# A change to a kernel

A Trainium2 kernel in Tile for eight cores. Each change is traced through the code before it is run; then its result is given, and at the end why.

## The inputs

From the reference program:

~~~python
D_MODEL = 2048
BATCH = 1
SEQ = 256
DEPTH = 1
MEM_LEN = 256
D_MIX = D_MODEL
POOL_WIDTH = D_MIX // 4
POOL_WINDOWS = (2, 4, 8, 16)
POOL_GROUPS = len(POOL_WINDOWS)
POOL_GROUP_DIM = POOL_WIDTH // POOL_GROUPS
MLA_V_DIM = 128
MLA_HEADS = (D_MIX // 2) // MLA_V_DIM
MLA_NOPE_DIM = 128
MLA_ROPE_DIM = 64
MLA_QK_DIM = MLA_NOPE_DIM + MLA_ROPE_DIM
Q_LORA_RANK = 512
KV_LORA_RANK = 256
X_HEADS = 4
X_WIDTH = D_MIX // 4
X_HEAD_DIM = X_WIDTH // X_HEADS
D_FF = 5632
CONV_WIDTH = 3
ROPE_THETA = 10000.0
NORM_EPS = 1e-6
Q_BLOCK = 128
IN_COLS = POOL_WIDTH + Q_LORA_RANK + KV_LORA_RANK + MLA_ROPE_DIM + X_WIDTH
IN_SPLITS = (
    POOL_WIDTH,
    POOL_WIDTH + Q_LORA_RANK,
    POOL_WIDTH + Q_LORA_RANK + KV_LORA_RANK,
    POOL_WIDTH + Q_LORA_RANK + KV_LORA_RANK + MLA_ROPE_DIM,
)
kernel_name = "hybrid_pool_mla_memxattn_convglu"
_drawn_inputs = setup_float32
def setup_float32(seed: int = 0) -> dict:
    key = jax.random.key(0)
    ks = jax.random.split(key, 24)
    f32 = jnp.float32
    L = DEPTH
    def nrm(k, shape, scale):
        return jax.random.normal(k, shape, f32) * scale
    def gain(k, n):
        return 1.0 + 0.02 * jax.random.normal(k, (L, n), f32)
    return {
        "x": nrm(ks[0], (BATCH, SEQ, D_MODEL), 1.0),
        "mem": nrm(ks[1], (BATCH, MEM_LEN, D_MODEL), 1.0),
        "g_mix": gain(ks[2], D_MODEL),
        "w_in": nrm(ks[3], (L, D_MODEL, IN_COLS), D_MODEL ** -0.5),
        "g_q_lat": gain(ks[4], Q_LORA_RANK),
        "w_q_up": nrm(ks[5], (L, Q_LORA_RANK, MLA_HEADS * MLA_QK_DIM), Q_LORA_RANK ** -0.5),
        "g_kv_lat": gain(ks[6], KV_LORA_RANK),
        "w_kv_up": nrm(ks[7], (L, KV_LORA_RANK, MLA_HEADS * (MLA_NOPE_DIM + MLA_V_DIM)), KV_LORA_RANK ** -0.5),
        "g_q_mla": gain(ks[8], MLA_QK_DIM),
        "g_k_mla": gain(ks[9], MLA_QK_DIM),
        "w_pool": nrm(ks[10], (L, POOL_GROUPS, POOL_GROUP_DIM, POOL_GROUP_DIM), POOL_GROUP_DIM ** -0.5),
        "pool_scale": 1.0 + 0.1 * jax.random.normal(ks[11], (L, POOL_WIDTH), f32),
        "g_mem": gain(ks[12], D_MODEL),
        "w_mem_kv": nrm(ks[13], (L, D_MODEL, 2 * X_WIDTH), D_MODEL ** -0.5),
        "g_q_x": gain(ks[14], X_HEAD_DIM),
        "g_k_x": gain(ks[15], X_HEAD_DIM),
        "w_o": nrm(ks[16], (L, D_MIX, D_MODEL), D_MIX ** -0.5),
        "g_ffn": gain(ks[17], D_MODEL),
        "w_gate": nrm(ks[18], (L, D_MODEL, D_FF), D_MODEL ** -0.5),
        "w_up": nrm(ks[19], (L, D_MODEL, D_FF), D_MODEL ** -0.5),
        "conv_w": nrm(ks[20], (L, CONV_WIDTH, D_FF), CONV_WIDTH ** -0.5),
        "conv_b": nrm(ks[21], (L, D_FF), 0.01),
        "w_down": nrm(ks[22], (L, D_FF, D_MODEL), D_FF ** -0.5),
    }
def setup_float32(seed=0):
    import zlib
    import numpy as np
    out = dict(_drawn_inputs(seed))
    spreads = {}
    factors = {'g_mix': 5.477,
     'g_q_lat': 8.0,
     'g_kv_lat': 8.0,
     'g_q_mla': 8.0,
     'g_k_mla': 8.0,
     'g_mem': 8.0,
     'g_q_x': 8.0,
     'g_k_x': 8.0,
     'g_ffn': 4.067,
     'conv_b': 26.708}
    for name, (base, spread) in spreads.items():
        noise = np.random.default_rng([zlib.crc32(name.encode()), seed]).standard_normal(out[name].shape)
        drawn = base * np.exp(spread * noise) if base else spread * noise
        out[name] = __import__('jax').numpy.asarray(drawn.astype(out[name].dtype))
    for name, factor in factors.items():
        out[name] = (out[name] * factor).astype(out[name].dtype)
    return out
def setup_inputs():
    return {k: jnp.asarray(v).astype(jnp.bfloat16) for k, v in setup_float32(0).items()}
~~~

## The kernel

This version passes the check below.

~~~python
import contextlib
import math
import numpy as np
import ml_dtypes
import concourse.bass as bass
from concourse import mybir
ACT = mybir.ActivationFunctionType
ALU = mybir.AluOpType
AX = mybir.AxisListType
BF = mybir.dt.bfloat16
F32 = mybir.dt.float32
F16 = mybir.dt.float16
EPS = 1e-6
ET = mybir.EngineType
GROUPS = [list(range(8))]
def input_shard_spec():
    a = ("core_a", "core_b", "hbm")
    return {
        "w_in": (None, None, a),
        "w_q_up": (None, None, a),
        "w_kv_up": (None, None, a),
        "w_pool": (None, ("core_a", "core_b"), None, "hbm"),
        "pool_scale": (None, a),
        "w_mem_kv": (None, None, a),
        "w_o": (None, None, a),
        "g_ffn": (None, a),
        "w_gate": (None, None, a),
        "w_up": (None, None, a),
        "conv_w": (None, None, a),
        "conv_b": (None, a),
        "w_down": (None, None, a),
    }
def _constants():
    bf = ml_dtypes.bfloat16
    tok = np.arange(256)
    band = np.zeros((4, 256, 256), np.float64)
    for g, w in enumerate((2, 4, 8, 16)):
        for t in range(256):
            lo = max(0, t - w + 1)
            band[g, lo : t + 1, t] += 1.0 / min(t + 1, w)
            band[g, t, t] -= 1.0
    band = band.reshape(4, 2, 128, 256).transpose(0, 2, 1, 3)
    inv = 1.0 / (10000.0 ** (np.arange(32, dtype=np.float32) / 32))
    ang = tok[:, None].astype(np.float32) * inv[None, :].astype(np.float32)
    cos, sin = np.cos(ang), np.sin(ang)
    c64 = np.concatenate([cos, cos], 1)
    s64 = np.concatenate([sin, sin], 1)
    cst = np.concatenate([c64.T, s64.T], 0)
    nat = 16.0 * np.stack([c64, s64], 1).reshape(2, 128, 2, 64).transpose(1, 0, 2, 3)
    ident = np.eye(128)
    q = np.arange(128)
    mask = np.where(q[None, :] <= q[:, None], 0.0, -1e30)
    cb = np.concatenate([ident, mask], 1)
    iskey = np.array([1.0, 1.0, 0.0, 0.0]).reshape(4, 1, 1) * np.ones((4, 128, 1))
    flag = np.concatenate([iskey, 1.0 - iskey], 2).astype(np.float32)
    band = band.reshape(4, 128, 512)
    return (
        np.ascontiguousarray(band).astype(np.float16),
        np.ascontiguousarray(cst).astype(np.float16),
        np.ascontiguousarray(nat).astype(np.float16),
        np.ascontiguousarray(cb).astype(bf),
        flag,
    )
def kernel(tc, ins, outs):
    nc = tc.nc
    band_np, cst_np, nat_np, cb_np, flag_np = _constants()
    flag_d = nc.inline_tensor(flag_np, "flag_const")
    band_d = nc.inline_tensor(band_np, "band_const")
    cst_d = nc.inline_tensor(cst_np, "cst_const")
    nat_d = nc.inline_tensor(nat_np, "nat_const")
    cb_d = nc.inline_tensor(cb_np, "cb_const")
    I = {k: (v[0] if k not in ("w_pool",) else v[0, 0]) for k, v in ins.items()}
    out = outs[0][0]
    with tc.sbuf_pool(name="w", bufs=1) as W, tc.psum_pool(name="ps", bufs=1) as PS:
        nsm = [0]
        early = contextlib.ExitStack()
        EP = early.enter_context(tc.sbuf_pool(name="early", bufs=1))
        def T(shape, dt, name):
            return W.tile(shape, dt, name=name)
        def col(name=None):
            nsm[0] += 1
            return W.tile([128, 1], F32, name=name or f"col{nsm[0]}")
        nc.scalar.preload_act_table_set("natural_log_exp_and_others")
        nhalf = W.tile([128, 4], F32, name="nhalf")
        nc.gpsimd.memset(nhalf[:], -0.5)
        consts = {}
        def const(v):
            if v not in consts:
                consts[v] = W.tile([128, 1], F32, name=f"const{len(consts)}")
                nc.gpsimd.memset(consts[v][:], v)
            return consts[v][:]
        for v in (256.0 * EPS, EPS / 256.0, 0.5 * EPS):
            const(v)
        def rsqrt(dst, src, scale, bias):
            nsm[0] += 1
            ln = W.tile([128, src.shape[-1]], F32, name=f"ln{nsm[0]}")
            nc.scalar.activation(
                ln[:], src, ACT.Ln, scale=scale, bias=const(bias) if isinstance(bias, float) else bias
            )
            nc.scalar.activation(dst, ln[:], ACT.Exp, scale=-0.5)
            return ln
        def pst(name, dt=F32):
            return PS.tile([128, 512 if dt == F32 else 1024], dt, tag="t", bufs=3, name=name)
        def psb(name):
            return PS.tile([128, 512], F32, tag="b", bufs=4, name=name)[:, 0:256]
        x_n = EP.tile([128, 2, 2048], BF, name="x_n")
        m_n = EP.tile([128, 2, 2048], BF, name="m_n")
        w_in = EP.tile([128, 16, 232], BF, name="w_in_s")
        cb = T([128, 256], BF, "cb")
        ident = cb[:, 0:128]
        maskb = cb[:, 128:256]
        idh = T([128, 128], F16, "idh")
        gm2 = T([128, 2, 16], BF, "gm2")
        z = T([128, 2, 8, 232], F16, "z")
        z_mine = T([128, 2, 232], F16, "z_mine")
        mkv = T([128, 8, 256], F16, "mkv")
        mkv_mine = T([128, 2, 128], F16, "mkv_mine")
        yA = T([128, 8, 256], BF, "yA")
        yA_mine = T([128, 256], BF, "yA_mine")
        yB = T([128, 8, 256], BF, "yB")
        yB_mine = T([128, 256], BF, "yB_mine")
        hT = [T([128, 8, 256], BF, f"hT{j}") for j in range(2)]
        h_mine = [T([128, 256], BF, f"h_mine{j}") for j in range(2)]
        st = T([128, 8, 2], F32, "st")
        st_mine = T([128, 2], F32, "st_mine")
        aT = [T([128, 8, 256], BF, f"aT{i}") for i in range(5)]
        a_mine = [T([128, 256], BF, f"a_mine{i}") for i in range(6)]
        aT5 = T([128, 4, 256], BF, "aT5")
        oT = hT
        o_mine = [T([128, 256], BF, f"o_mine{t}") for t in range(2)]
        shared = [z, mkv, yA, yB, *hT, st, *aT, aT5]
        with tc.collective(
            replica_groups=GROUPS, shared_outs=[s[:] for s in shared], sems=16
        ) as cc, tc.manual_schedule(
            engines={ET.PE, ET.Activation, ET.DVE, ET.Pool, ET.SP}
        ):
            sem_it = iter(cc.sems)
            def send(dst, src, acquire, repeat="R p f -> S p R f", sizes=None):
                s = next(sem_it)
                inc = cc.remote_dma_broadcast_einops(dst, src, remote_sem=s, repeat=repeat, sizes=sizes)
                cc.wait_inc(s, inc, acquire=[acquire])
            def gate(dma, after):
                tc.add_manual_dep(
                    dma.ins, after.ins.name,
                    mybir.DependencyInfo(mybir.DependencyClass.Sync, mybir.DependencyReason.DATA),
                    reason="keep the DMA queues free for the exchange",
                )
            ld = nc.sync.dma_start
            stg = T([64, 128], BF, "stg")
            nc.gpsimd.memset(stg[:], 0.0)
            stg2 = T([32, 128], BF, "stg2")
            nc.gpsimd.memset(stg2[:], 0.0)
            ld(out=x_n[:, 0, :], in_=I["x"][0:128, :])
            ld(out=cb[:], in_=cb_d[:, :])
            ld(out=gm2[:, 0, :], in_=I["g_mix"].rearrange("(p k) -> p k", k=16))
            ld(out=x_n[:, 1, :], in_=I["x"][128:256, :])
            w_inv = I["w_in"].rearrange("(p k) c -> p k c", k=16)
            ld(out=w_in[:, 0:8, :], in_=w_inv[:, 0:8, :])
            ld(out=w_in[:, 8:16, :], in_=w_inv[:, 8:16, :])
            ld(out=gm2[:, 1, :], in_=I["g_mem"].rearrange("(p k) -> p k", k=16))
            w_mem = EP.tile([128, 16, 128], BF, name="w_mem")
            ld(out=w_mem[:], in_=I["w_mem_kv"].rearrange("(p k) c -> p k c", k=16))
            ld(out=m_n[:, 0, :], in_=I["mem"][0:128, :])
            gkl = T([128, 2], BF, "gkl")
            ld(out=gkl[:], in_=I["g_kv_lat"].rearrange("(p k) -> p k", k=2))
            wkv = T([128, 2, 256], BF, "wkv")
            ld(out=wkv[:], in_=I["w_kv_up"].rearrange("(p k) c -> p k c", k=2))
            pid_sp = nc.sync.partition_id()
            h_sp = pid_sp // 2
            flag = T([128, 2], F32, "flag")
            ld(out=flag[:], in_=flag_d[bass.ds(h_sp, 1), :, :].rearrange("o p c -> (o p) c"))
            ld(out=stg2[0:1, :], in_=ins["g_q_mla"][:, 0:128])
            ld(out=stg2[1:2, :], in_=ins["g_k_mla"][:, 0:128])
            ld(out=stg2[5:6, 0:64], in_=ins["g_q_mla"][:, 128:192])
            ld(out=stg2[5:6, 64:96], in_=ins["g_q_mla"][:, 160:192])
            ld(out=stg2[5:6, 96:128], in_=ins["g_q_mla"][:, 128:160])
            ld(out=stg2[4:5, 0:64], in_=ins["pool_scale"][:, :])
            ld(out=stg2[2:3, :], in_=ins["g_q_x"][:, :])
            ld(out=stg2[3:4, :], in_=ins["g_k_x"][:, :])
            pid_pe = nc.tensor.partition_id()
            h_pe = pid_pe // 2
            v_pe = h_pe * 256 + 1024 + (pid_pe % 2) * 64
            onesb = T([128, 1], BF, "onesb")
            nc.gpsimd.memset(onesb[:], 1.0)
            onesf = T([128, 128], F32, "onesf")
            nc.gpsimd.memset(onesf[:], 1.0)
            warm = T([128, 128], BF, "warm")
            nc.vector.memset(warm[:], 0.0)
            pw = PS.tile([128, 512], F32, name="pw")
            def fill(n):
                for _ in range(n):
                    nc.tensor.matmul(pw[:, 0:128], warm[:], warm[:], start=True, stop=True)
            fill(28)
            def transposed(xn, t, nm, gain=None):
                xT = EP.tile([128, 16, 128], BF if gain is None else F16, tag="xT", bufs=2, name=f"{nm}T{t}")
                for half in range(2):
                    ps = pst(f"{nm}tp{t}{half}", BF)
                    for k in range(8):
                        nc.tensor.transpose(ps[:, k * 128 : k * 128 + 128], xn[:, t, half * 8 + k :: 16], ident)
                    hk = slice(half * 8, half * 8 + 8)
                    src = ps.rearrange("p (k t) -> p k t", k=8)
                    if gain is not None:
                        nc.vector.tensor_tensor(
                            xT[:, hk, :], src, gain[:, hk].unsqueeze(2).broadcast_to([128, 8, 128]), ALU.mult
                        )
                    elif half == 0 or t == 0:
                        nc.vector.tensor_copy(xT[:, hk, :], src)
                    else:
                        nc.scalar.activation(xT[:, hk, :], src, ACT.Copy)
                return xT
            nc.vector.tensor_copy(idh[:], ident)
            idf = T([128, 128], F32, "idf")
            nc.vector.tensor_copy(idf[:], ident)
            xTs, rss = [], []
            for t in range(2):
                scr = EP.tile([128, 2048], BF, tag="scr", bufs=1, name=f"xscr{t}")
                ms = col()
                nc.scalar.activation(scr[:], x_n[:, t, :], ACT.Square, scale=16.0 / math.sqrt(2048.0), accum_out=ms[:])
                rs = col()
                rsqrt(rs[:], ms[:], 1.0, 256.0 * EPS)
                rss.append(rs)
                xTs.append(transposed(x_n, t, "x", gm2[:, 0, :]))
            evz = []
            for t in range(2):
                ps = psb(f"zps{t}")
                for k in range(16):
                    nc.tensor.matmul(ps[:, 0:232], xTs[t][:, k, :], w_in[:, k, :], start=(k == 0), stop=(k == 15))
                evz.append(nc.scalar.activation(z_mine[:, t, :], ps[:, 0:232], ACT.Copy, scale=rss[t][:]))
                send(z[:, t], z_mine[:, t, :], z[:, t])
            def ldz(out, in_):
                gate(ld(out=out, in_=in_), evz[1])
            wq = T([128, 4, 192], BF, "wq")
            nat = T([128, 2, 2, 64], F16, "nat")
            ldz(nat[:], nat_d[:, :, :, :])
            gkr = T([128, 64], BF, "gkr")
            ldz(gkr[:], ins["g_k_mla"][:, 128:192].broadcast_to([128, 64]))
            ldz(wq[:], I["w_q_up"].rearrange("(p k) c -> p k c", k=4))
            gql = T([128, 4], BF, "gql")
            ldz(gql[:], I["g_q_lat"].rearrange("(p k) -> p k", k=4))
            cst = T([128, 256], F16, "cst")
            ldz(cst[:], cst_d[:, :])
            ldz(m_n[:, 1, :], I["mem"][128:256, :])
            band = T([128, 512], F16, "band")
            ldz(band[:], band_d[bass.ds(h_sp, 1), :, :].rearrange("o p c -> (o p) c"))
            wpool = T([128, 64], BF, "wpool")
            ldz(wpool[:], I["w_pool"])
            ldz(stg[48:50, :], I["g_ffn"].rearrange("(j p) -> j p", p=128))
            cw = I["conv_w"].rearrange("j c -> (j c)")
            ldz(stg[0:33, 0:64], cw.rearrange("(r c) -> r c", c=64))
            ldz(stg[0:32, 64:128], cw[64:2112].rearrange("(r c) -> r c", c=64))
            ldz(stg[33:44, 0:64], I["conv_b"].rearrange("(r c) -> r c", c=64))
            ldz(stg[33:43, 64:128], I["conv_b"][64:704].rearrange("(r c) -> r c", c=64))
            xr = T([128, 2, 256], BF, "xr")
            ldz(xr[:], I["x"][:, bass.ds(pid_sp * 256, 256)].rearrange("(t p) c -> p t c", p=128))
            wgu = T([128, 16, 2, 704], BF, "wgu")
            guc = []
            for c0, c1, kk in ((0, 256, 8), (256, 704, 4)):
                for s, nm in ((0, "w_gate"), (1, "w_up")):
                    src = I[nm].rearrange("(k p) c -> p k c", p=128)
                    for k in range(0, 16, kk):
                        guc.append((wgu[:, k : k + kk, s, c0:c1], src[:, k : k + kk, c0:c1]))
            ldz(*guc[0])
            w_memg = EP.tile([128, 16, 128], F16, name="w_memg")
            for k in range(0, 16, 4):
                nc.vector.tensor_tensor(
                    w_memg[:, k : k + 4, :], w_mem[:, k : k + 4, :],
                    gm2[:, 1, k : k + 4].unsqueeze(2).broadcast_to([128, 4, 128]), ALU.mult,
                )
            mTs, mrs = [], []
            mps2 = PS.tile([128, 512], F32, tag="b", bufs=4, name="mps")
            mps = [mps2[:, 0:256], mps2[:, 256:512]]
            msm = T([128, 2], F32, "msm")
            rsm = T([128, 2], F32, "rsm")
            ms2 = col()
            def mem_sq(t):
                scr = EP.tile([128, 2048], BF, tag="scr", bufs=1, name=f"mscr{t}")
                a = 16.0 / math.sqrt(2048.0)
                ms = msm[:, t : t + 1]
                if t == 0:
                    nc.scalar.activation(scr[:], m_n[:, t, :], ACT.Square, scale=a, accum_out=ms)
                else:
                    nc.scalar.activation(scr[:, 0:1024], m_n[:, t, 0:1024], ACT.Square, scale=a, accum_out=ms)
                    nc.vector.scalar_tensor_tensor(
                        scr[:, 1024:2048], m_n[:, t, 1024:2048], a * a, m_n[:, t, 1024:2048], ALU.mult, ALU.mult, accum_out=ms2[:]
                    )
                    nc.vector.tensor_tensor(ms, ms, ms2[:], ALU.add)
            def mem_up(t):
                for k in range(16):
                    nc.tensor.matmul(mps[t][:, 0:128], mTs[t][:, k, :], w_memg[:, k, :], start=(k == 0), stop=(k == 15))
            def mem_norm():
                sk, rk, fk = (T([128, 2], F32, n) for n in ("sk", "rk", "fk"))
                for t in range(2):
                    kscr = W.tile([128, 128], BF, name=f"kscr{t}")
                    nc.scalar.activation(
                        kscr[:], mps[t][:, 0:128], ACT.Square, scale=rsm[:, t : t + 1], accum_out=sk[:, t : t + 1]
                    )
                rsqrt(rk[:], sk[:], 1.0 / 128.0, EPS / 256.0)
                nc.vector.tensor_scalar(fk[:], rk[:], flag[:, 0:1], flag[:, 1:2], ALU.mult, ALU.add)
                for t in range(2):
                    ev = nc.vector.tensor_scalar(
                        mkv_mine[:, t, :], mps[t][:, 0:128], rsm[:, t : t + 1], fk[:, t : t + 1], ALU.mult, ALU.mult
                    )
                return ev
            fill(10)
            mem_sq(0)
            mTs.append(transposed(m_n, 0, "m"))
            wkvs = T([128, 2, 256], F16, "wkvs")
            for k in range(2):
                nc.vector.tensor_scalar(wkvs[:, k, :], wkv[:, k, :], gkl[:, k : k + 1], None, ALU.mult)
            cg = T([128, 2, 2, 64], F32, "cg")
            nc.gpsimd.tensor_tensor(cg[:], nat[:], gkr[:].unsqueeze(1).unsqueeze(1).broadcast_to([128, 2, 2, 64]), ALU.mult)
            wqs = T([128, 4, 256], F16, "wqs")
            def q_weights():
                for k in range(4):
                    nc.vector.tensor_scalar(wqs[:, k, 0:192], wq[:, k, :], gql[:, k : k + 1], None, ALU.mult)
                nc.vector.tensor_scalar(wqs[:, :, 192:224], wqs[:, :, 160:192], -1.0, None, ALU.mult)
                nc.vector.tensor_copy(wqs[:, :, 224:256], wqs[:, :, 128:160])
            stT = T([128, 52], F32, "stT")
            gqk = col("gqk")
            ggx = col("ggx")
            csg = T([128, 256], F32, "csg")
            st2 = T([128, 8], F32, "st2")
            def vectors():
                pstg = pst("pstg2", BF)
                nc.tensor.transpose(pstg[:, 0:8], stg2[0:8, :], cb[0:8, 0:8])
                nc.vector.tensor_copy(st2[:], pstg[:, 0:8])
                nc.vector.tensor_scalar(gqk[:], st2[:, 0:1], st2[:, 1:2], 0.0625, ALU.mult, ALU.mult)
                nc.vector.tensor_tensor(ggx[:], st2[:, 2:3], st2[:, 3:4], ALU.mult)
            def rope_table():
                nc.vector.tensor_scalar(csg[:], cst[:], st2[:, 5:6], 0.0625, ALU.mult, ALU.mult)
            def vectors2():
                pstg = pst("pstg", BF)
                nc.tensor.transpose(pstg[:, 0:52], stg[0:52, :], cb[0:52, 0:52])
                nc.vector.tensor_copy(stT[:], pstg[:, 0:52])
            zf = z.rearrange("p t r c -> p t (r c)")
            qT = T([128, 2, 256], F16, "qT")
            kT = T([128, 2, 256], F16, "kT")
            v_s = T([128, 2, 128], F16, "v_s")
            S192 = 1.0 / math.sqrt(192.0)
            D = [dict() for _ in range(2)]
            def scr2(name):
                return W.tile([128, 512], BF, tag="scr2", bufs=4, name=name)
            latb = T([128, 6, 256], F16, "lat")
            pqd = {}
            def q_sq():
                sql = pqd["sql"] = T([128, 4, 256], BF, "sql")
                nc.vector.tensor_tensor(sql[:], latb[:, 2:6, :], latb[:, 2:6, :], ALU.mult)
            def mla_lat(t):
                d, zt = D[t], zf[:, t, :]
                ps = pst(f"ztp{t}", F16)
                for k in range(2):
                    nc.tensor.transpose(ps[:, k * 128 : k * 128 + 128], zt[:, 1024 + k : 1280 : 2], idh[:])
                for k in range(4):
                    nc.tensor.transpose(ps[:, 256 + k * 128 : 384 + k * 128], zt[:, 512 + k : 1024 : 4], idh[:])
                lat = latb[:, :, t * 128 : t * 128 + 128]
                nc.vector.tensor_copy(lat[:, 0:2, :], ps[:, 0:256].rearrange("p (k t) -> p k t", k=2))
                msk = col()
                nc.scalar.activation(scr2(f"sk{t}")[:, 0:256], zt[:, 1024:1280], ACT.Square, scale=1.0 / 16.0, accum_out=msk[:])
                nc.vector.tensor_copy(lat[:, 2:6, :], ps[:, 256:768].rearrange("p (k t) -> p k t", k=4))
                if t == 1:
                    q_sq()
                msr = col()
                nc.scalar.activation(scr2(f"sr{t}")[:, 0:64], zt[:, 1280:1344], ACT.Square, scale=16.0 * S192, accum_out=msr[:])
                d["skv"], d["ask"], a, d["rea"] = col(), col(), col(), col()
                ln = rsqrt(d["skv"][:], msk[:], 1.0, EPS / 256.0)
                nc.scalar.activation(d["ask"][:], ln[:], ACT.Exp, scale=0.5)
                nc.vector.tensor_scalar(a[:], msk[:], EPS / 256.0, None, ALU.add)
                nc.vector.tensor_scalar(d["rea"][:], msr[:], EPS, a[:], ALU.add, ALU.mult)
                kr = zt[:, 1280:1344]
                ta = T([128, 64], F32, f"ta{t}")
                tb = T([128, 64], F32, f"tb{t}")
                nc.gpsimd.tensor_tensor(ta[:], kr, cg[:, t, 0, :], ALU.mult)
                nc.gpsimd.tensor_tensor(tb[:], kr, cg[:, t, 1, :], ALU.mult)
                kro = d["kro"] = T([128, 64], F32, f"kro{t}")
                nc.gpsimd.tensor_tensor(kro[:, 0:32], ta[:, 0:32], tb[:, 32:64], ALU.subtract)
                nc.gpsimd.tensor_tensor(kro[:, 32:64], ta[:, 32:64], tb[:, 0:32], ALU.add)
                d["lat"] = lat
            def mla_up(t):
                d, zt, lat = D[t], zf[:, t, :], D[t]["lat"]
                pkv = d["pkv"] = psb(f"pkv{t}")
                for k in range(2):
                    nc.tensor.matmul(pkv, lat[:, k, :], wkvs[:, k, :], start=(k == 0), stop=(k == 1))
                n2 = col()
                nc.scalar.activation(scr2(f"sn{t}")[:, 0:128], pkv[:, 0:128], ACT.Square, scale=S192, accum_out=n2[:])
                d["rkn"] = col()
                rsqrt(d["rkn"][:], n2[:], 1.0, d["rea"][:])
            def mla_q():
                pq = pqd["pq"] = PS.tile([128, 2, 256], F32, tag="b", bufs=4, name="pq")
                for s in range(2):
                    for k in range(4):
                        nc.tensor.matmul(
                            pq[:, s, :], wqs[:, k, s * 128 : s * 128 + 128], latb[:, 2 + k, :],
                            start=(k == 0), stop=(k == 3),
                        )
                sq = pqd["sq"] = T([128, 2, 256], BF, "sq")
            def mla_qs():
                nc.scalar.activation(pqd["sq"][:], pqd["pq"][:], ACT.Square)
            def mla_k(t):
                d = D[t]
                rkn = d["rkn"]
                kn = T([128, 256], F16, f"kn{t}")
                nc.vector.tensor_scalar(kn[:, 0:128], d["pkv"][:, 0:128], rkn[:], None, ALU.mult)
                nc.vector.tensor_scalar(
                    kn[:, 128:256].rearrange("p (a b) -> p a b", a=2),
                    d["kro"][:].unsqueeze(1).broadcast_to([128, 2, 64]), rkn[:], d["ask"][:], ALU.mult, ALU.mult,
                )
                pk = pst(f"pk{t}", F16)
                for s in range(2):
                    nc.tensor.transpose(pk[:, s * 128 : s * 128 + 128], kn[:, s * 128 : s * 128 + 128], idh[:])
                d["pk"] = pk
            def mla_kt(t):
                nc.vector.tensor_copy(
                    kT[:, :, t * 128 : t * 128 + 128], D[t]["pk"][:, 0:256].rearrange("p (s t) -> p s t", s=2)
                )
            def mla_v(t):
                nc.scalar.activation(v_s[:, t, :], D[t]["pkv"][:, 128:256], ACT.Copy, scale=D[t]["skv"][:])
            def mla_qt():
                nc.scalar.activation(qT[:, 0, :], pqd["pq"][:, 0, :], ACT.Copy, scale=gqk[:])
                nc.vector.tensor_tensor(qT[:, 1, :], pqd["pq"][:, 1, :], csg[:], ALU.mult)
            rqm = T([128, 2], F32, "rqm")
            def mla_qk():
                pq, sq = pqd["pq"], pqd["sq"]
                pss = pst("pss")
                for t in range(2):
                    tk = slice(t * 128, t * 128 + 128)
                    nc.tensor.matmul(pss[:, t : t + 1], sq[:, 0, tk], onesb[:], start=True, stop=False)
                    nc.tensor.matmul(pss[:, t : t + 1], sq[0:64, 1, tk], onesb[0:64], start=False, stop=True)
                    for k in range(4):
                        nc.tensor.matmul(
                            pss[:, 2 + t : 3 + t], pqd["sql"][:, k, tk], onesb[:], start=(k == 0), stop=(k == 3)
                        )
                eq = T([128, 2], F32, "eq")
                nc.vector.tensor_scalar(
                    eq[:], pss[:, 2:4], 192.0 / 256.0 / 512.0 * EPS, 192.0 / 65536.0 * EPS * EPS, ALU.mult, ALU.add
                )
                ln = T([128, 2], F32, "lnq")
                for t in range(2):
                    nc.scalar.activation(
                        ln[:, t : t + 1], pss[:, t : t + 1], ACT.Ln, scale=1.0 / 256.0, bias=eq[:, t : t + 1]
                    )
                nc.scalar.activation(rqm[:], ln[:], ACT.Exp, scale=-0.5)
            def softmax(d, psc, rq, nk, nm):
                mx = col()
                nc.vector.reduce_max(mx[:], psc[:, 0:nk], AX.X)
                nb = col()
                nc.vector.tensor_scalar(nb[:], mx[:], rq, -1.0, ALU.mult, ALU.mult)
                d["pe"] = T([128, 256], F16, f"pe{nm}")
                d["sm"] = col()
                nc.scalar.activation(d["pe"][:, 0:nk], psc[:, 0:nk], ACT.Exp, bias=nb[:], scale=rq, accum_out=d["sm"][:])
            def probs(d, nk, nm):
                rc = col()
                nc.vector.reciprocal(rc[:], d["sm"][:])
                pn = T([128, 256], F16, f"pn{nm}")
                nc.vector.tensor_scalar(pn[:, 0:nk], d["pe"][:, 0:nk], rc[:], None, ALU.mult)
                pp = d["pp"] = pst(f"pp{nm}", F16)
                for s in range(nk // 128):
                    nc.tensor.transpose(pp[:, s * 128 : s * 128 + 128], pn[:, s * 128 : s * 128 + 128], idh[:])
            def mla_sc(t):
                d, tk = D[t], slice(t * 128, t * 128 + 128)
                nk = (t + 1) * 128
                psc = psb(f"psc{t}")
                nc.tensor.matmul(psc[:, 0:nk], qT[:, 0, tk], kT[:, 0, 0:nk], start=True, stop=False)
                nc.tensor.matmul(psc[:, 0:nk], qT[:, 1, tk], kT[:, 1, 0:nk], start=False, stop=False)
                nc.tensor.matmul(psc[:, tk], ident, maskb, start=False, stop=True)
                softmax(d, psc, rqm[:, t : t + 1], nk, str(t))
            def mla_pv(t):
                d, tk = D[t], slice(t * 128, t * 128 + 128)
                nk = (t + 1) * 128
                pT = T([128, 2, 128], F16, f"pT{t}")
                nc.vector.tensor_copy(pT[:, 0 : t + 1, :], d["pp"][:, 0:nk].rearrange("p (s t) -> p s t", t=128))
                py = psb(f"py{t}")
                for s in range(t + 1):
                    nc.tensor.matmul(py[:, 0:128], v_s[:, s, :], pT[:, s, :], start=(s == 0), stop=(s == t))
                return nc.scalar.activation(yB_mine[:, tk], py[:, 0:128], ACT.Copy)
            def pool_a():
                pd = psb("pd")
                for t in range(2):
                    nc.tensor.matmul(
                        pd, zf[:, t, bass.ds(h_pe * 128, 128)], band[:, t * 256 : t * 256 + 256], start=(t == 0), stop=(t == 1)
                    )
                dT = T([128, 256], BF, "dT")
                nc.scalar.activation(dT[:], pd, ACT.Copy)
                return dT
            def pool_b(dT):
                pyp = psb("pyp")
                nc.tensor.matmul(pyp[0:64, :], wpool[:], dT[:], start=True, stop=True)
                nc.vector.tensor_scalar(yA_mine[0:64, :], pyp[0:64, :], st2[0:64, 4:5], 16.0, ALU.mult, ALU.mult)
            mf = mkv.rearrange("p r c -> p (r c)")
            qx = T([128, 256], F16, "qx")
            rqx = T([128, 2], F32, "rqx")
            kx = T([128, 256], F16, "kx")
            pxT = T([128, 2, 256], F16, "pxT")
            M = [dict() for _ in range(2)]
            def mem_q():
                pqx = pst("pqx", F16)
                for t in range(2):
                    nc.tensor.transpose(
                        pqx[:, t * 128 : t * 128 + 128], zf[:, t, bass.ds(h_pe * 128 + 1344, 128)], idh[:]
                    )
                sqx = scr2("sqx")
                nc.scalar.activation(sqx[:, 0:256], pqx[:, 0:256], ACT.Square)
                nc.vector.tensor_scalar(qx[:], pqx[:, 0:256], ggx[:], None, ALU.mult)
                pqs = pst("pqs")
                for n in range(2):
                    nc.tensor.matmul(
                        pqs[:, n : n + 1], sqx[:, n * 128 : n * 128 + 128], onesb[:], start=True, stop=True
                    )
                rsqrt(rqx[:], pqs[:, 0:2], 1.0, 0.5 * EPS)
            def mem_k():
                pkx = pst("pkx", F16)
                for t in range(2):
                    nc.tensor.transpose(pkx[:, t * 128 : t * 128 + 128], mf[:, bass.ds(h_pe * 256 + t * 128, 128)], idh[:])
                nc.vector.tensor_copy(kx[:], pkx[:, 0:256])
            def mem_sc(t):
                psc = psb(f"pscx{t}")
                nc.tensor.matmul(psc, qx[:, t * 128 : t * 128 + 128], kx[:], start=True, stop=True)
                softmax(M[t], psc, rqx[:, t : t + 1], 256, f"x{t}")
            def mem_p(t):
                nc.vector.tensor_copy(
                    pxT[:, :, t * 128 : t * 128 + 128], M[t]["pp"][:, 0:256].rearrange("p (s t) -> p s t", s=2)
                )
            def mem_v():
                pym = psb("pym")
                for s in range(2):
                    nc.tensor.matmul(pym[0:64, :], mf[:, bass.ds(v_pe + s * 128, 64)], pxT[:, s, :], start=(s == 0), stop=(s == 1))
                return nc.scalar.activation(yA_mine[64:128, :], pym[0:64, :], ACT.Copy, scale=16.0)
            fill(10)
            mla_lat(0)
            fill(4)
            mla_up(0)
            mla_lat(1)
            fill(4)
            mla_up(1)
            vectors()
            mem_up(0)
            mla_k(0)
            q_weights()
            mla_q()
            mla_k(1)
            rope_table()
            mla_qs()
            mla_kt(0)
            mla_qt()
            mla_kt(1)
            mem_sq(1)
            fill(8)
            mla_qk()
            mTs.append(transposed(m_n, 1, "m"))
            mem_up(1)
            mla_sc(0)
            mla_sc(1)
            mem_q()
            rsqrt(rsm[:], msm[:], 1.0, 256.0 * EPS)
            evm = mem_norm()
            send(mkv[:], mkv_mine.rearrange("p t f -> p (t f)"), mkv[:])
            early.close()
            mla_v(0)
            mla_v(1)
            dT = pool_a()
            fill(4)
            probs(D[0], 128, "0")
            probs(D[1], 256, "1")
            fill(6)
            mla_pv(0)
            mem_k()
            evb = mla_pv(1)
            send(yB[:], yB_mine[:], yB[:])
            mem_sc(0)
            mem_sc(1)
            pool_b(dT)
            fill(14)
            probs(M[0], 256, "x0")
            mem_p(0)
            fill(8)
            probs(M[1], 256, "x1")
            mem_p(1)
            fill(7)
            eva = mem_v()
            send(yA[:], yA_mine[:], yA[:])
            fill(4)
            vectors2()
            nc.scalar.preload_act_table_set("silu_and_others")
            def ldm(out, in_, after=None):
                gate(ld(out=out, in_=in_), after or evm)
            woA = T([128, 8, 256], BF, "woA")
            woB = T([128, 8, 256], BF, "woB")
            ldm(woB[:], I["w_o"][512:1536].rearrange("(r p) c -> p r c", p=128))
            ldm(woA[0:64], I["w_o"][0:512].rearrange("(r p) c -> p r c", p=64))
            ldm(woA[64:128], I["w_o"][1536:2048].rearrange("(r p) c -> p r c", p=64))
            ldm(*guc[1])
            for g in guc[2:4]:
                ldm(*g, after=eva)
            late = contextlib.ExitStack()
            LP = late.enter_context(tc.sbuf_pool(name="late", bufs=1, reuse_waits="tile"))
            wd = LP.tile([128, 5, 8, 256], BF, name="wd")
            wd5 = LP.tile([128, 4, 256], BF, name="wd5")
            x2 = [T([128, 256], F32, f"x2_{j}") for j in range(2)]
            pst_ = pst("pstat")
            sqs, po = [], []
            for j in range(2):
                cj = slice(j * 128, j * 128 + 128)
                po.append(psb(f"po{j}"))
                for t in range(2):
                    nc.tensor.matmul(po[j][:, t * 128 : t * 128 + 128], xr[:, t, cj], ident, start=(t == 0), stop=False)
                for r in range(8):
                    nc.tensor.matmul(po[j], woB[:, r, cj], yB[:, r, :], start=False, stop=False)
            fill(8)
            for j in range(2):
                cj = slice(j * 128, j * 128 + 128)
                for r in range(8):
                    nc.tensor.matmul(po[j], woA[:, r, cj], yA[:, r, :], start=False, stop=(r == 7))
                nc.vector.tensor_scalar(h_mine[j][:], po[j], stT[:, 48 + j : 49 + j], None, ALU.mult)
                send(hT[j][:], h_mine[j][:], hT[j][:])
                sq = T([128, 256], BF, f"sqo{j}")
                nc.scalar.activation(sq[:], po[j], ACT.Square)
                sqs.append(sq)
            for t in range(2):
                for j in range(2):
                    nc.tensor.matmul(
                        pst_[:, t : t + 1], sqs[j][:, t * 128 : t * 128 + 128], onesb[:], start=(j == 0), stop=(j == 1)
                    )
            evh = nc.vector.tensor_copy(st_mine[:], pst_[:, 0:2])
            send(st[:], st_mine[:], st[:])
            for j in range(2):
                nc.scalar.activation(x2[j][:], po[j], ACT.Copy)
            for g in guc[4:]:
                ldm(*g, after=evh)
            wdv = I["w_down"].rearrange("(r f) c -> r f c", r=8)
            for i in range(5):
                ldm(wd[:, i], wdv[:, i * 128 : i * 128 + 128, :].rearrange("r p c -> p r c"), after=evh)
            for r in range(8):
                ldm(wd5[r * 16 : r * 16 + 16], wdv[r, 640:704, :].rearrange("(i p) c -> p i c", p=16), after=evh)
            rb = T([128, 256], F32, "rb")
            x2n = T([128, 2, 256], F32, "x2n")
            def ffn_norm():
                ss = T([128, 2], F32, "ss")
                nc.vector.tensor_reduce(ss[:], st.rearrange("p r t -> p t r"), AX.X, ALU.add)
                mf_ = T([128, 2], F32, "mf_")
                nc.vector.tensor_scalar(mf_[:], ss[:], 1.0 / 2048.0, EPS, ALU.mult, ALU.add)
                rf = T([128, 2], F32, "rf")
                nc.gpsimd.tensor_tensor(rf[:], mf_[:], nhalf[:, 0:2], ALU.pow)
                prb = pst("prb")
                for t in range(2):
                    dg = T([128, 128], F32, f"dg{t}")
                    nc.vector.tensor_scalar(dg[:], idf[:], rf[:, t : t + 1], None, ALU.mult)
                    nc.tensor.matmul(prb[:, t * 128 : t * 128 + 128], onesf[:], dg[:], start=True, stop=True)
                nc.vector.tensor_copy(rb[:], prb[:, 0:256])
            def residual():
                for t in range(2):
                    pr = pst(f"pr{t}")
                    for j in range(2):
                        nc.tensor.transpose(pr[:, j * 128 : j * 128 + 128], x2[j][:, t * 128 : t * 128 + 128], idf[:])
                    nc.vector.tensor_copy(x2n[:, t, :], pr[:, 0:256])
            fill(10)
            wl = LP.tile([128, 16, 128], BF, name="wl")
            korder = [(j, r) for j in range(2) for r in range(8)]
            for i in range(6):
                np_ = 128 if i < 5 else 64
                if i < 5:
                    pg = psb(f"pg{i}")
                    pu = psb(f"pu{i}")
                    for s, p_ in ((0, pg), (1, pu)):
                        for n, (j, r) in enumerate(korder):
                            nc.tensor.matmul(
                                p_[:], wgu[:, 2 * r + j, s, i * 128 : i * 128 + 128], hT[j][:, r, :],
                                start=(n == 0), stop=(n == 15),
                            )
                    if i == 0:
                        ffn_norm()
                    if i == 1:
                        residual()
                    if i == 2:
                        for s in range(2):
                            nc.vector.tensor_copy(wl[:, :, s * 64 : s * 64 + 64], wgu[:, :, s, 640:704])
                    pu_ap = pu[:]
                else:
                    pg = psb(f"pg{i}")
                    for n, (j, r) in enumerate(korder):
                        nc.tensor.matmul(
                            pg[:], wl[:, 2 * r + j, :], hT[j][:, r, :], start=(n == 0), stop=(n == 15)
                        )
                    u5 = T([64, 256], F32, "u5")
                    nc.scalar.activation(u5[:], pg[64:128, :], ACT.Copy)
                    pu_ap = u5[:]
                gs = T([128, 258], BF, f"gs{i}")
                nc.gpsimd.memset(gs[:, 0:2], 0.0)
                w_c = [stT[0:np_, 11 * j + 2 * i : 11 * j + 2 * i + 1] for j in range(3)]
                b_c = stT[0:np_, 33 + 2 * i : 34 + 2 * i]
                nc.vector.tensor_tensor(gs[0:np_, 2:258], pg[0:np_, :], rb[0:np_, :], ALU.mult)
                c1 = LP.tile([128, 256], F32, tag="c1", bufs=2, name=f"c1_{i}")
                nc.vector.tensor_scalar(c1[0:np_], gs[0:np_, 2:258], w_c[2], b_c, ALU.mult, ALU.add)
                c2 = LP.tile([128, 256], F32, tag="c2", bufs=2, name=f"c2_{i}")
                nc.vector.scalar_tensor_tensor(c2[0:np_], gs[0:np_, 1:257], w_c[1], c1[0:np_], ALU.mult, ALU.add)
                c3 = LP.tile([128, 256], F32, tag="c3", bufs=2, name=f"c3_{i}")
                nc.vector.scalar_tensor_tensor(c3[0:np_], gs[0:np_, 0:256], w_c[0], c2[0:np_], ALU.mult, ALU.add)
                sl = LP.tile([128, 256], BF, tag="sl", bufs=2, name=f"sl{i}")
                nc.scalar.activation(sl[0:np_], c3[0:np_], ACT.Silu)
                sr = LP.tile([128, 256], BF, tag="sr", bufs=2, name=f"sr{i}")
                nc.vector.tensor_tensor(sr[0:np_], pu_ap, rb[0:np_, :], ALU.mult)
                nc.vector.tensor_tensor(a_mine[i][0:np_, :], sl[0:np_], sr[0:np_], ALU.mult)
                if i < 5:
                    send(aT[i][:], a_mine[i][:], aT[i][:])
                else:
                    send(aT5[:], a_mine[i][0:64, :], aT5[:], "R (i p) f -> S (R p) i f", {"i": 4})
            pdn = [psb(f"pdn{t}") for t in range(2)]
            for t in range(2):
                tk = slice(t * 128, t * 128 + 128)
                for i in range(5):
                    for r in range(8):
                        nc.tensor.matmul(pdn[t], aT[i][:, r, tk], wd[:, i, r, :], start=(i == 0 and r == 0), stop=False)
                for i in range(4):
                    nc.tensor.matmul(pdn[t], aT5[:, i, tk], wd5[:, i, :], start=False, stop=(i == 3))
                nc.vector.tensor_tensor(o_mine[t][:], pdn[t], x2n[:, t, :], ALU.add)
                send(oT[t][:], o_mine[t][:], oT[t][:])
                nc.sync.dma_start(out=out[tk, :], in_=oT[t].rearrange("p r c -> p (r c)"))
            late.close()
~~~

## The check

Each version is built for the chip and then run in the instruction-level simulator with its race detector on. The run must end, and the outputs must be finite and agree with the reference within bounds. A version can fail by a data race, a semaphore race, a deadlock, NaN or inf, wrong values, a read of memory that it has not written, or a refusal by the build. The simulator fills memory that was never written with NaN and refuses most reads of bytes that still belong to an earlier tile. Tile gives a tile its slot at its first write; tiles of one tag take their slots in the order in which the code first writes them, while other ready work may be reordered; a deadlock over slots is found when the kernel is built.

## Change 1, to the kernel above

~~~diff
--- before.py
+++ after.py
@@ -191,22 +191,24 @@
                 for _ in range(n):
                     nc.tensor.matmul(pw[:, 0:128], warm[:], warm[:], start=True, stop=True)
             fill(28)
+            def transposed_half(xn, t, half, xT, nm, gain=None):
+                ps = pst(f"{nm}tp{t}{half}", BF)
+                for k in range(8):
+                    nc.tensor.transpose(ps[:, k * 128 : k * 128 + 128], xn[:, t, half * 8 + k :: 16], ident)
+                hk = slice(half * 8, half * 8 + 8)
+                src = ps.rearrange("p (k t) -> p k t", k=8)
+                if gain is not None:
+                    nc.vector.tensor_tensor(
+                        xT[:, hk, :], src, gain[:, hk].unsqueeze(2).broadcast_to([128, 8, 128]), ALU.mult
+                    )
+                else:
+                    nc.vector.tensor_copy(xT[:, hk, :], src)
+            def xT_tile(t, nm, dt=BF):
+                return EP.tile([128, 16, 128], dt, tag="xT", bufs=2, name=f"{nm}T{t}")
             def transposed(xn, t, nm, gain=None):
-                xT = EP.tile([128, 16, 128], BF if gain is None else F16, tag="xT", bufs=2, name=f"{nm}T{t}")
+                xT = xT_tile(t, nm, BF if gain is None else F16)
                 for half in range(2):
-                    ps = pst(f"{nm}tp{t}{half}", BF)
-                    for k in range(8):
-                        nc.tensor.transpose(ps[:, k * 128 : k * 128 + 128], xn[:, t, half * 8 + k :: 16], ident)
-                    hk = slice(half * 8, half * 8 + 8)
-                    src = ps.rearrange("p (k t) -> p k t", k=8)
-                    if gain is not None:
-                        nc.vector.tensor_tensor(
-                            xT[:, hk, :], src, gain[:, hk].unsqueeze(2).broadcast_to([128, 8, 128]), ALU.mult
-                        )
-                    elif half == 0 or t == 0:
-                        nc.vector.tensor_copy(xT[:, hk, :], src)
-                    else:
-                        nc.scalar.activation(xT[:, hk, :], src, ACT.Copy)
+                    transposed_half(xn, t, half, xT, nm, gain)
                 return xT
             nc.vector.tensor_copy(idh[:], ident)
             idf = T([128, 128], F32, "idf")
@@ -271,19 +273,12 @@
             mps = [mps2[:, 0:256], mps2[:, 256:512]]
             msm = T([128, 2], F32, "msm")
             rsm = T([128, 2], F32, "rsm")
-            ms2 = col()
             def mem_sq(t):
                 scr = EP.tile([128, 2048], BF, tag="scr", bufs=1, name=f"mscr{t}")
                 a = 16.0 / math.sqrt(2048.0)
                 ms = msm[:, t : t + 1]
                 if t == 0:
                     nc.scalar.activation(scr[:], m_n[:, t, :], ACT.Square, scale=a, accum_out=ms)
-                else:
-                    nc.scalar.activation(scr[:, 0:1024], m_n[:, t, 0:1024], ACT.Square, scale=a, accum_out=ms)
-                    nc.vector.scalar_tensor_tensor(
-                        scr[:, 1024:2048], m_n[:, t, 1024:2048], a * a, m_n[:, t, 1024:2048], ALU.mult, ALU.mult, accum_out=ms2[:]
-                    )
-                    nc.vector.tensor_tensor(ms, ms, ms2[:], ALU.add)
             def mem_up(t):
                 for k in range(16):
                     nc.tensor.matmul(mps[t][:, 0:128], mTs[t][:, k, :], w_memg[:, k, :], start=(k == 0), stop=(k == 15))
@@ -333,7 +328,7 @@
                 nc.tensor.transpose(pstg[:, 0:52], stg[0:52, :], cb[0:52, 0:52])
                 nc.vector.tensor_copy(stT[:], pstg[:, 0:52])
             zf = z.rearrange("p t r c -> p t (r c)")
-            qT = T([128, 2, 256], F16, "qT")
+            qT = [T([128, 256], F16, f"qT{n}") for n in range(2)]
             kT = T([128, 2, 256], F16, "kT")
             v_s = T([128, 2, 128], F16, "v_s")
             S192 = 1.0 / math.sqrt(192.0)
@@ -344,7 +339,7 @@
             pqd = {}
             def q_sq():
                 sql = pqd["sql"] = T([128, 4, 256], BF, "sql")
-                nc.vector.tensor_tensor(sql[:], latb[:, 2:6, :], latb[:, 2:6, :], ALU.mult)
+                nc.gpsimd.tensor_tensor(sql[:], latb[:, 2:6, :], latb[:, 2:6, :], ALU.mult)
             def mla_lat(t):
                 d, zt = D[t], zf[:, t, :]
                 ps = pst(f"ztp{t}", F16)
@@ -357,8 +352,6 @@
                 msk = col()
                 nc.scalar.activation(scr2(f"sk{t}")[:, 0:256], zt[:, 1024:1280], ACT.Square, scale=1.0 / 16.0, accum_out=msk[:])
                 nc.vector.tensor_copy(lat[:, 2:6, :], ps[:, 256:768].rearrange("p (k t) -> p k t", k=4))
-                if t == 1:
-                    q_sq()
                 msr = col()
                 nc.scalar.activation(scr2(f"sr{t}")[:, 0:64], zt[:, 1280:1344], ACT.Square, scale=16.0 * S192, accum_out=msr[:])
                 d["skv"], d["ask"], a, d["rea"] = col(), col(), col(), col()
@@ -374,6 +367,8 @@
                 kro = d["kro"] = T([128, 64], F32, f"kro{t}")
                 nc.gpsimd.tensor_tensor(kro[:, 0:32], ta[:, 0:32], tb[:, 32:64], ALU.subtract)
                 nc.gpsimd.tensor_tensor(kro[:, 32:64], ta[:, 32:64], tb[:, 0:32], ALU.add)
+                if t == 1:
+                    q_sq()
                 d["lat"] = lat
             def mla_up(t):
                 d, zt, lat = D[t], zf[:, t, :], D[t]["lat"]
@@ -415,8 +410,8 @@
             def mla_v(t):
                 nc.scalar.activation(v_s[:, t, :], D[t]["pkv"][:, 128:256], ACT.Copy, scale=D[t]["skv"][:])
             def mla_qt():
-                nc.scalar.activation(qT[:, 0, :], pqd["pq"][:, 0, :], ACT.Copy, scale=gqk[:])
-                nc.vector.tensor_tensor(qT[:, 1, :], pqd["pq"][:, 1, :], csg[:], ALU.mult)
+                nc.scalar.activation(qT[0][:], pqd["pq"][:, 0, :], ACT.Copy, scale=gqk[:])
+                nc.vector.tensor_tensor(qT[1][:], pqd["pq"][:, 1, :], csg[:], ALU.mult)
             rqm = T([128, 2], F32, "rqm")
             def mla_qk():
                 pq, sq = pqd["pq"], pqd["sq"]
@@ -459,8 +454,8 @@
                 d, tk = D[t], slice(t * 128, t * 128 + 128)
                 nk = (t + 1) * 128
                 psc = psb(f"psc{t}")
-                nc.tensor.matmul(psc[:, 0:nk], qT[:, 0, tk], kT[:, 0, 0:nk], start=True, stop=False)
-                nc.tensor.matmul(psc[:, 0:nk], qT[:, 1, tk], kT[:, 1, 0:nk], start=False, stop=False)
+                nc.tensor.matmul(psc[:, 0:nk], qT[0][:, tk], kT[:, 0, 0:nk], start=True, stop=False)
+                nc.tensor.matmul(psc[:, 0:nk], qT[1][:, tk], kT[:, 1, 0:nk], start=False, stop=False)
                 nc.tensor.matmul(psc[:, tk], ident, maskb, start=False, stop=True)
                 softmax(d, psc, rqm[:, t : t + 1], nk, str(t))
             def mla_pv(t):
@@ -534,6 +529,9 @@
             vectors()
             mem_up(0)
             mla_k(0)
+            mla_v(0)
+            mla_v(1)
+            mem_sq(1)
             q_weights()
             mla_q()
             mla_k(1)
@@ -542,20 +540,18 @@
             mla_kt(0)
             mla_qt()
             mla_kt(1)
-            mem_sq(1)
-            fill(8)
+            mTs.append(xT_tile(1, "m"))
+            transposed_half(m_n, 1, 0, mTs[1], "m")
             mla_qk()
-            mTs.append(transposed(m_n, 1, "m"))
-            mem_up(1)
+            transposed_half(m_n, 1, 1, mTs[1], "m")
             mla_sc(0)
             mla_sc(1)
+            mem_up(1)
             mem_q()
             rsqrt(rsm[:], msm[:], 1.0, 256.0 * EPS)
             evm = mem_norm()
             send(mkv[:], mkv_mine.rearrange("p t f -> p (t f)"), mkv[:])
             early.close()
-            mla_v(0)
-            mla_v(1)
             dT = pool_a()
             fill(4)
             probs(D[0], 128, "0")
~~~

### Trace

1. The hunks, in order.
 - `transposed` is split into `transposed_half` and `xT_tile`. It touches tags `xT` and `t`; the ACT copy for the second half at t=1 becomes a VectorE copy.
 - `ms2` and the whole `else:` body of `mem_sq` are removed. This touches `msm`, `scr`, `m_n[:, 1]`.
 - `qT` becomes two [128,256] F16 tiles, with new indices in `mla_qt` and `mla_sc`.
 - `q_sq` moves from VectorE to GpSimd and later inside `mla_lat(1)`. It touches `latb` and `sql`.
 - `mla_v(0)`, `mla_v(1)` and `mem_sq(1)` move up behind `mla_k(0)`.
 - `fill(8)` goes; the two halves of the mem transpose stand around `mla_qk`, and `mem_up(1)` comes after `mla_sc(1)`.

2. Transpose split. For x, `transposed(x_n, t, "x", gm2[:, 0, :])` still gets an F16 tile and two halves with gain. For m, t=0, `mTs.append(transposed(m_n, 0, "m"))` gives BF with two VectorE copies, as before. For t=1, `mTs.append(xT_tile(1, "m"))` puts the tile at `mTs[1]`, since one element is already there. Half 0 writes k 0..7 and half 1 writes k 8..15, so all 16 are written before `mem_up(1)` reads k=0..15. The copies read a PSUM tile and write bf16 to SBUF, which VectorE may do.

3. Tag `xT`, bufs 2: first writes run xT0, xT1, mT0, mT1. mT0 needs one of the x tiles read to the end, and mT1 another. Both x tiles are last read by the z matmuls, far ahead on the PE queue. No cycle arises here.

4. Tag `t`, bufs 3, from `vectors()` on: pstg2, pk0, pk1, mtp10, pss, mtp11, pqx, pqs. Does mtp10 find a free slot? pstg2's last reader is the `st2` copy on VectorE, which is ahead of the mtp10 copy. pss needs a slot that pk0 leaves after `mla_kt(0)`, or pk1 after `mla_kt(1)`; both copies precede the mtp10 copy in VectorE order. mtp11 takes another freed slot, and mtp10's own reader is the VectorE copy issued before `eq` in `mla_qk`. Each wait points backwards, so the tag makes progress.

5. Tag `b`, bufs 4: live at `mla_q` are pkv0, pkv1, mps, pq. With `mla_v` early, pkv0 and pkv1 end sooner: pkv0 after `mla_k(0)` and `mla_v(0)`, pkv1 after `mla_k(1)` and `mla_v(1)`. pq ends after `mla_qs` and `mla_qt`. psc0 and psc1 then have free slots, and mps lives until `mem_norm`. `mem_up(1)` after `mla_sc(1)` needs no new slot, since `mps[1]` is the second half of the tile already held. Slots get looser, not tighter.

6. `mla_v` early: it reads `D[t]["pkv"]` and `D[t]["skv"]`. `skv` is written by `ln = rsqrt(d["skv"][:], msk[:], 1.0, EPS / 256.0)` in `mla_lat`, and pkv by the two matmuls of `mla_up`. Both calls for both t precede. `v_s` is a persistent tile whose readers come in `mla_pv`. The order holds.

7. The mps bank: `mem_up(0)` finishes its group with k=15 stop before `mem_up(1)` starts one with `start=(k == 0)`. By the Trainium skill's PSUM page, `first_mm` clears bits over the bank, not data, so the finished sum in columns 0..127 survives; columns 256..383 get the second. No two groups are open at once.

8. `q_sq` on GpSimd: `latb` and `sql` are both from `T(...)`, hence SBUF, so the PSUM ban does not bite. At its new place in `mla_lat(1)`, `nc.vector.tensor_copy(lat[:, 2:6, :], ...)` has been issued for t=0 and t=1, covering columns 0..255 of rows 2..5. Its reader is `mla_qk`, later, through `pqd["sql"]`, which is set by then. Tile places the cross-engine waits from those accesses.

9. `qT`: element 0 is written by ACT as `qT[0][:]`, element 1 by VectorE as `qT[1][:]`. `mla_sc` reads `qT[0][:, tk]` and `qT[1][:, tk]`, each [128,128]. No leftover use of `qT[:, ...]` appears in the printed kernel.

10. `mem_sq`. Trip t=0: `scr` allocated, `ms = msm[:, 0:1]`, and the Square over [128,2048] writes it through `accum_out=ms`. Trip t=1: `scr` allocated under tag `scr` but never written, so it takes no slot; `ms = msm[:, 1:2]` is formed; `if t == 0:` is false and nothing follows. The call `mem_sq(1)` emits no instruction. Who then writes `msm[:, 1:2]`? The removed lines held the ACT Square with `accum_out=ms` and `nc.vector.tensor_tensor(ms, ms, ms2[:], ALU.add)`. The moved call adds nothing, and `transposed_half` writes only `ps` and `xT`.

11. Is `msm` written elsewhere? The other mentions are `msm = T([128, 2], F32, "msm")`, which only allocates, and `rsqrt(rsm[:], msm[:], 1.0, 256.0 * EPS)`, which reads both columns. There is no memset. So four bytes per partition in column 1 are read by `nc.scalar.activation(ln[:], src, ACT.Ln, ...)` without a writer. `msm` is from pool W with bufs 1 and its own name, so no earlier tile shares those bytes in the printed code; they are never written and hold NaN in the simulator.

12. Would the value matter? `ln` is [128,2], and column 1 is NaN. `rsm[:, 1:2]` becomes NaN, enters the scale of the t=1 `kscr` Square, `sk`, `rk`, `fk`, and `mkv_mine[:, 1, :]`, which is broadcast to all cores. `kx` and the memory values then carry NaN into `yA` and the output. Nothing masks it. It is independent of schedule and core.

13. Does anything fail before that? Steps 3 to 5 give no slot cycle at build, and operands are legal by steps 2, 8 and 9. The allocated but unwritten `mscr1` has no accessor; what the builder makes of such a tile is not shown in the printed code.

14. Forecast: the certain fault is the Ln activation reading `msm[:, 1:2]`, which lost its only writer. On every schedule the first event is a read of never-written memory; NaN in `rsm` and the outputs is its consequence. A report phrased as NaN is the nearest alternative. The other hunks close.

Verdict before the run: it reads memory that it has not written, or goes out of bounds (chance of passing: 3 in 100).

### Result

The version read memory that it had not written, or went out of bounds.

~~~text
concourse.bass_interp.WorkerFailure: Worker process crashed during simulation: 1 (exit code 1), 2 (exit code 1), 3 (exit code 1), 4 (exit code 1), 5 (exit code 1), 6 (exit code 1), 7 (exit code 1), 8 (exit code 1)
Worker 1 raised RuntimeError: Attempt to read data for sbuf tensor msm_347 (id: 74) accessed memory that's partially uninitialized
(The other workers' errors are in this exception's `raised`, and on stderr.)
~~~

## Trying a fix

Steps 10 and 11 found this: `msm_347` is the tile `msm`, partially uninitialized because column 1 has no writer while `rsqrt(rsm[:], msm[:], ...)` reads both. The repair must make `mem_sq(1)` write `msm[:, 1:2]`; dropping the `if t == 0:` guard keeps its new place.

~~~diff
--- before.py
+++ after.py
@@ -278,6 +278,5 @@
                 a = 16.0 / math.sqrt(2048.0)
                 ms = msm[:, t : t + 1]
-                if t == 0:
-                    nc.scalar.activation(scr[:], m_n[:, t, :], ACT.Square, scale=a, accum_out=ms)
+                nc.scalar.activation(scr[:], m_n[:, t, :], ACT.Square, scale=a, accum_out=ms)
             def mem_up(t):
                 for k in range(16):
~~~

Both calls now sum 2048 squares with the same scale, so both columns of `msm` are written before the Ln. `mscr1` now takes the one slot of tag `scr`, but its predecessor `mscr0` ends with an earlier ACT instruction. The load of `m_n[:, 1, :]` is gated only on `evz[1]`, which is earlier on ACT, so no cycle arises. The remaining risk is a fault elsewhere in the reordered code that the crash hid, which steps 3 to 9 make small. Chance of passing: 92 in 100.

The patched version passed the check.

The patched version passed, so both columns of `msm` are written before the Ln reads them; it was not run on a chip. The patch cures the fault: `mem_sq(1)` computes the missing sum at its new place. It gives up no part of the change, which had itself removed the VectorE half of that sum. The other hunks passed together; no run tested one alone.

## Why change 1 failed

The rule comes from the check: memory that was never written may not be read by an instruction such as this Ln activation, and one unwritten column of its operand is enough. Before the change the `else:` branch protected these lines, with its own Square into `ms` and the add of `ms2`.

On a chip. A chip would be harmed too (not run): by the code, column 1 would hold whatever the SBUF held, and that scales the t=1 rows of `mkv_mine` through `rsm[:, 1:2]`, which are broadcast to all cores.

The trace in hindsight. The forecast was right. Steps 10 and 11 decided it, and step 14 rightly put the uninitialized read ahead of NaN; the message confirms that order.

Step 13 left open what the builder makes of the unwritten `mscr1`; the run reached the simulator, so the build did not refuse it. Step 5's relief of tag `b` and step 8's GpSimd operand also got through the build. The failing run does not settle the values that the other hunks produce; the patched version, differing only in `mem_sq`, does so for the simulator.

To carry over. When a change removes a branch of a helper that is called once per index, check for each index that the slice of the shared tile is still written before any instruction reads it, alone or as part of the whole tile.
